# A change to a kernel

A Trainium2 kernel in raw Bass. Each change is traced through the code before it is run; then its result is given, and at the end why.

## The inputs

From the reference program:

~~~python
D_MODEL = 1024
BATCH = 1
SEQ = 256
DEPTH = 2
A_HEADS = 4
A_KEY_DIM = 128
A_VAL_DIM = 128
A_KEY_WIDTH = A_HEADS * A_KEY_DIM
A_WIDTH = A_HEADS * A_VAL_DIM
HGRN_CHUNK = 64
B_WIDTH = D_MODEL - A_WIDTH
B_BLOCKS = 8
B_BLOCK_DIM = B_WIDTH // B_BLOCKS
B_CONV = 4
RG_C = 8.0
C_HEADS = 16
C_HEAD_DIM = D_MODEL // C_HEADS
Q_BLOCK = 128
D_FF = 2816
FFN_CONV = 3
EPS = 1e-6
N_EVEN = (DEPTH + 1) // 2
N_ODD = DEPTH // 2
EVEN_SIZES = (A_KEY_WIDTH, A_KEY_WIDTH, A_WIDTH, A_WIDTH, B_WIDTH, B_WIDTH)
EVEN_IN = sum(EVEN_SIZES)
ODD_SIZES = (D_MODEL, D_MODEL, D_MODEL, C_HEADS)
ODD_IN = sum(ODD_SIZES)
N_MIXERS = 2
N_EVEN_2 = (DEPTH + 1) // 2
N_ODD_2 = DEPTH // 2
MLA_HEADS = 16
QK_NOPE = 64
QK_ROPE = 32
V_DIM = 64
Q_LORA = 384
KV_LORA = 256
MLA_IN = Q_LORA + KV_LORA + QK_ROPE
ROPE_THETA = 10000.0
NEG_INF = -1e30
S5_GROUP = 16
S5_GROUPS = D_MODEL // S5_GROUP
S5_STATE = 64
DT_MIN = 0.001
DT_MAX = 0.1
N_EXPERTS = 8
TOP_K = 2
D_FF_EXPERT = 3584
def setup_inputs(seed=0):
    out = dict(first_inputs(seed))
    for name, value in second_inputs(seed + 1).items():
        if name != "x":
            out[name + "_2"] = value
    return out
def setup_inputs(seed=0):
    import zlib
    import numpy as np
    out = dict(_drawn_inputs(seed))
    spreads = {}
    factors = {'hgrn_lb_logits': 4.924,
     'rg_ba': 8.0,
     'rg_bx': 8.0,
     'ffn_conv_b': 3.364,
     'mix_norm_2': 2.893,
     'mla_q_norm_2': 8.0,
     'mla_kv_norm_2': 5.224,
     's5_lambda_re_2': 64.0,
     's5_lambda_im_2': 26.824,
     's5_log_dt_2': 39.2,
     's5_b_re_2': 59.384,
     's5_b_im_2': 50.248,
     's5_c_re_2': 29.936,
     's5_c_im_2': 51.24,
     'ffn_norm_2': 3.825}
    for name, (base, spread) in spreads.items():
        noise = np.random.default_rng([zlib.crc32(name.encode()), seed]).standard_normal(out[name].shape)
        drawn = base * np.exp(spread * noise) if base else spread * noise
        out[name] = __import__('jax').numpy.asarray(drawn.astype(out[name].dtype))
    for name, factor in factors.items():
        out[name] = (out[name] * factor).astype(out[name].dtype)
    return out
~~~

## The kernel

This version passes the check below. Parts that the changes do not touch are left out, as marked.

~~~python
from contextlib import ExitStack
import numpy as np
import concourse.bass as bass
from concourse import mybir
P = 128
T = 256
D = 1024
KD = D // P
HEADS = 16
HD = D // HEADS
ROPE = 32
EPS = 1e-6
# ... lines 13 to 36 left out
CAP = 88
# ... lines 38 to 44 left out
TURN_B = float(np.float32(np.floor((2 * np.pi - TURN_A) * 2.0**21) / 2.0**21))
TURN_C = float(np.float32(2 * np.pi - TURN_A - TURN_B))
INV_TURN = float(np.float32(1 / (2 * np.pi)))
# ... lines 48 to 130 left out
def build_program(nc, a):
    ctx = ExitStack()
    with ctx:
# ... lines 134 to 156 left out
        tiny = sb("tiny", [P, 24, 8])
        idx = sb("idx", [P, 2, 8], mybir.dt.uint32)
        col = sb("col", [P, 32])
        crowded = sb("crowded", [P, 1], mybir.dt.int32)
        pos_i = sb("pos_i", [1, T], mybir.dt.int32)
        rows_in = nc.dram_tensor("rows_in", (EXPERTS * T, D), F32, kind="Internal").ap()
        rows_out = nc.dram_tensor("rows_out", ((EXPERTS + 2) * CAP, D), F32, kind="Internal").ap()
# ... lines 164 to 168 left out
        before = cst[:, CST["before"]:CST["before"] + P]
# ... lines 170 to 194 left out
        def y_sum(d):
            return ps[:, d // 5, d % 5 * CAP:d % 5 * CAP + CAP]
        def pair(f, k):
            return ps[:, 4 + f % 2 * 2 + k, 0:T]
        def gate_up(f, k):
            return ps[:, 4 + f % 2, k * CAP:(k + 1) * CAP]
# ... lines 201 to 229 left out
        act_own, dve_own = sem("act_own"), sem("dve_own")
# ... lines 231 to 310 left out
        xg = part(12, 3)[:, 0:KD * CAP].rearrange("p (a n) -> p a n", a=KD)
        first_picks = [part(i)[:, 0:2 * CAP].rearrange("p (g n) -> p g n", g=2) for i in (22, 23)]
        ye = part(18, 4)[0:CAP]
        weighted = part(17)[:, 0:2 * CAP].rearrange("p (g n) -> p g n", g=2)
        place = part(23)[0:CAP]
        ysum = part(26, 3)[:, 0:KD * CAP].rearrange("p (a n) -> p a n", a=KD)
# ... lines 317 to 332 left out
        (LMAX, LD0, LD1, LD2, LSUM, LREC, LB, OML, SPA, SPE, SPL, SPM, SP4, SP8, LG0, LG1, MX0, MX1,
         IX0, IX1, CB0, CB1, GA, GB) = range(24)
        scale_of = {"fox": 1.0, "mla": float(np.float32((HD + ROPE) ** -0.5))}
# ... lines 336 to 349 left out
        xl = lead[0][0:CAP, 2 * D:3 * D]
# ... lines 351 to 353 left out
        no_rows = mixT[0:CAP, 0:4].rearrange("p a n -> p (a n)")
# ... lines 355 to 432 left out
        def _(pool):
# ... lines 434 to 438 left out
            for e in range(EXPERTS):
                pool.dma_start(rows_in[e * T:e * T + CAP, :], no_rows).then_inc(mo["scattered"], 16)
            for e in range(EXPERTS - 1, EXPERTS + 2):
                pool.dma_start(rows_out[e * CAP:(e + 1) * CAP, :], no_rows
# ... lines 443 to 451 left out
            def load(e):
                if e > 2:
                    pool.wait_ge(mo["loaded"], 16 * (e - 2))
                pool.dma_start(xl, rows_in[e * T:e * T + CAP, :]).then_inc(mo["loaded"], 16)
# ... lines 456 to 464 left out
            for e in range(EXPERTS - 1):
# ... lines 466 to 469 left out
                pool.dma_start(rows_out[e * CAP:(e + 1) * CAP, :], ye).then_inc(mo["ystored"], 16)
# ... lines 471 to 478 left out
        def _(act):
# ... lines 480 to 709 left out
            def s5_parameters(k):
# ... lines 711 to 718 left out
                act.activation(s5p[:, COS], s5p[:, ABS], ACT.Sin, scale=-1.0,
                               bias=float(np.pi / 2)).then_inc(s5["trig"], 1)
            def mla():
# ... lines 722 to 729 left out
                act.activation(cos, mag_, ACT.Sin, scale=-1.0, bias=float(np.pi / 2)
# ... lines 731 to 746 left out
            def s5_mixer():
# ... lines 748 to 755 left out
                def sincos(q):
# ... lines 757 to 761 left out
                    act.activation(scs[q % 2], scs[q % 2], ACT.Sin, scale=-TWO_PI_SAFE,
                                   bias=float(np.pi / 2)).then_inc(s5["sincos"], 1)
# ... lines 764 to 816 left out
            def experts_gathered():
                with act.Fori(0, EXPERTS * FE_TILES // 4) as i:
                    for j in range(4):
                        n = i * 4 + (FT0["moe"] + j)
                        act.wait_ge(up_ready, 2 * n + 2)
                        act.activation(gbuf[j][:, 0:CAP], gate_up(j, 0), ACT.Silu
                                       ).then_inc(gate_act, 1)
            def experts():
                act.wait_ge(mo["flag"], 1)
                with act.If(act.value_load(crowded[0:1, 0:1], min_val=0, max_val=1) == 1):
# ... lines 827 to 837 left out
                with act.Else():
# ... lines 839 to 841 left out
                    act.activation(ysum[:, 5:8], ps[:, 1, 0:3 * CAP].rearrange("p (a n) -> p a n", a=3),
# ... lines 843 to 845 left out
                    act.activation(ye[:, 512:1024], ps[0:CAP, 3, :], ACT.Copy
# ... lines 847 to 911 left out
        def _(pe):
# ... lines 913 to 946 left out
            def linear(phase, src, ready, first, some=None, ring=WORK, bank0=4):
                tiles, k = LINEAR[phase]
                per = UNIT_TILES if k == KD else tiles
                for i in some or range(tiles):
# ... lines 951 to 962 left out
                    if i % per == per - 1 or i == tiles - 1:
                        pe.wait_ge(tile_ready, n + 1)
                        pe.sem_inc(slot_free, 1)
# ... lines 966 to 976 left out
            def feed_forward(phase):
# ... lines 978 to 1026 left out
                pe.sem_inc(slot_free, 1)
            def dense_seven(phase):
# ... lines 1029 to 1097 left out
                pe.sem_inc(slot_free, 1)
            def hgrn_rglru():
                tiles = LINEAR["even_in"][0]
                def project(i):
# ... lines 1102 to 1115 left out
                    if i % UNIT_TILES == UNIT_TILES - 1 or i == tiles - 1:
                        pe.wait_ge(tile_ready, i + 1)
                        pe.sem_inc(slot_free, 1)
# ... lines 1119 to 1265 left out
            def values(phase, src, k, n0):
                units = len(phase_units(phase))
                for half in range(2):
# ... lines 1269 to 1277 left out
                    if units == 2 or half == 1:
                        pe.wait_ge(at["vtile"], n0 + 2 * half + 2)
                        pe.sem_inc(slot_free, 1)
# ... lines 1281 to 1341 left out
            def s5_mixer():
# ... lines 1343 to 1376 left out
                def glu(i, chunks):
# ... lines 1378 to 1389 left out
                    if chunks[-1] == KD - 1:
                        m.then_inc(tile_ready, 1)
                        if i % UNIT_TILES == UNIT_TILES - 1 or i == 2 * KD - 1:
                            pe.wait_ge(tile_ready, n + 1)
                            pe.sem_inc(slot_free, 1)
# ... lines 1395 to 1486 left out
            def experts_dense():
                pe.sem_inc(mo["gathered"], 2 * EXPERTS)
# ... lines 1489 to 1534 left out
                pe.sem_inc(acc_ready, KD)
# ... lines 1536 to 1541 left out
            def experts_gathered():
                def gather(e):
                    pe.wait_ge(mo["pick"], 2 * e + 2)
                    for b in range(2):
                        for k in range(4):
                            c = 4 * b + k
                            for g in range(2):
                                for s in range(0, P, STRIP):
                                    m = pe.matmul(ps[s:s + STRIP, 2 * e + b, k * CAP:(k + 1) * CAP],
# ... lines 1551 to 1554 left out
                def turn_rows(loads):
                    pe.wait_ge(mo["loaded"], loads)
                    for b in range(2):
                        for k in range(4):
                            for s in range(0, P, STRIP):
                                o = (4 * b + k) * P + s
                                m = pe.matmul(ps[s:s + STRIP, 2 + b, k * CAP:(k + 1) * CAP],
                                              xl[:, o:o + STRIP], ident[0:CAP, 0:CAP],
                                              start=True, stop=True, skip_group_check=True)
                        m.then_inc(mo["gathered"], 1)
                def turn_sums(copies, bank0=6):
                    pe.wait_ge(mo["yetaken"], copies)
                    for d in range(KD):
                        m = pe.transpose(ps[0:CAP, bank0 + d // 4, d % 4 * P:d % 4 * P + P],
# ... lines 1569 to 1571 left out
                def turn_place():
                    pe.wait_ge(mo["weighted"], 2)
                    for g in range(2):
                        m = pe.transpose(ps[0:CAP, 2, g * P:(g + 1) * P], weighted[:, g], ident)
# ... lines 1576 to 1596 left out
                def down(j, loads, hids):
# ... lines 1598 to 1603 left out
                    for d in range(KD):
                        for s in range(0, P, STRIP):
                            o = d * P + s
                            m = pe.matmul(y_sum(d)[s:s + STRIP], w[:, o:o + STRIP],
                                          hid[j][:, 0:CAP], start=False, stop=False,
# ... lines 1609 to 1657 left out
            def experts():
                pe.sem_inc(moe_free, RING)
# ... lines 1660 to 1663 left out
                with pe.If(pe.value_load(crowded[0:1, 0:1], min_val=0, max_val=1) == 0):
# ... lines 1665 to 1667 left out
            pe.sem_inc(slot_free, SLOTS)
# ... lines 1669 to 1704 left out
        def _(dve):
            own = Order(dve, dve_own)
# ... lines 1707 to 2173 left out
                    dve.wait_ge(s5["bu"], q + 1)
                    own.mark(dve.tensor_tensor(E, ur, sin_, ALU.mult))
                    own.mark(dve.tensor_tensor(B, ui, sin_, ALU.mult))
                    dve.wait_ge(s5["sincos"], 2 * q + 2)
                    own.mark(dve.tensor_tensor(C, ui, cos_, ALU.mult))
                    dve.tensor_tensor(A, ur, cos_, ALU.mult).then_inc(s5["rotated"], 1)
                    if q + 1 < KD:
                        if q:
                            dve.wait_ge(s5["state"], q)
                        turns(q + 1)
                    own.wait()
                    if q + 1 < KD:
                        phase(q + 1)
                    own.mark(dve.tensor_tensor(flat(C), flat(C), flat(E), ALU.subtract))
                    dve.wait_ge(s5["rotated"], q + 1)
                    own.mark(dve.tensor_tensor(flat(A), flat(A), flat(B), ALU.add))
                    own.wait()
                    for src, dst in ((A, B), (C, E)):
                        for j in range(4):
                            own.mark(dve.tensor_tensor_scan(
                                dst[:, j],
                                s5p[:, MAG2, 4 * q + j:4 * q + j + 1].to_broadcast([P, PAIRS]),
                                src[:, j], 0.0, ALU.mult, ALU.add))
                    if q:
                        skip(q - 1)
                    own.wait()
                    dve.tensor_tensor(flat(A), flat(B), flat(cos_), ALU.mult)
                    own.mark(dve.scalar_tensor_tensor(out=flat(C), in0=flat(E), scalar=-1.0,
                                                      in1=flat(sin_), op0=ALU.mult, op1=ALU.mult))
                    own.wait()
                    dve.scalar_tensor_tensor(out=flat(B), in0=flat(B), scalar=-1.0,
                                             in1=flat(sin_), op0=ALU.mult, op1=ALU.mult)
                    dve.scalar_tensor_tensor(out=flat(E), in0=flat(E), scalar=-1.0,
                                             in1=flat(cos_), op0=ALU.mult, op1=ALU.mult
                                             ).then_inc(s5["state"], 1)
                skip(KD - 1)
                dve.tensor_tensor(wr[:, :, :], wr[:, :, :], v("ffn_norm", 8, KD).rearrange(
                    "p (c o) -> p c o", o=1).to_broadcast([P, KD, EXPERTS]), ALU.mult
                    ).then_inc(rt["weights"], 1)
                dve.wait_ge(rt["weights"], 1)
                for c in range(KD):
                    dve.wait_ge(tile_taken, TILE0["s5_glu"] + 2 * c + 2)
                    step(dve.tensor_tensor(mixT[:, c], mixT[:, c], sq[:, c], ALU.mult))
                    dve.tensor_tensor(xT[:, c], xT[:, c], mixT[:, c], ALU.add).then_inc(x_ready, 1)
            def skip(q):
                dve.wait_ge(s5["y"], q + 1)
                dve.scalar_tensor_tensor(out=sq[:, q], in0=proj[:, q], scalar=v("s5_d", q),
                                         in1=ps[:, q % 2, 0:T], op0=ALU.mult, op1=ALU.add
                                         ).then_inc(s5["ysum"], 1)
            def router():
                dve.wait_ge(rt["logits"], 1)
                ix = tiny[:, IX0:IX0 + 2, :]
                lg = [col[:, 8 + 8 * g:16 + 8 * g] for g in range(2)]
                dve.tensor_copy(col[:, 8:24], ps[:, 2, 0:16]).then_inc(rt["sums"], 1)
                dve.wait_ge(rt["sums"], 1)
                for g in range(2):
                    own.mark(dve.max(tiny[:, MX0 + g, :], lg[g]))
                own.wait()
                for g in range(2):
                    own.mark(dve.max_index(idx[:, g, :], tiny[:, MX0 + g, :], lg[g]))
                own.wait()
                step(dve.tensor_copy(ix, idx[:, :, :]))
                for g in range(2):
                    own.mark(dve.tensor_scalar(tiny[:, LD0 + g, :], iota8, tiny[:, IX0 + g, 1:2], None,
                                               ALU.is_equal))
                own.wait()
                for g in range(2):
                    dve.scalar_tensor_tensor(out=sel[:, g], in0=iota8, scalar=tiny[:, IX0 + g, 0:1],
                                             in1=tiny[:, LD0 + g, :], op0=ALU.is_equal, op1=ALU.add
                                             ).then_inc(mo["sel"], 1)
                dve.wait_ge(rt["root"], 2)
                step(dve.reciprocal(col[:, 2:4], col[:, 0:2]))
                for g in range(2):
                    dve.tensor_scalar(tiny[:, GA, g:g + 1], tiny[:, MX0 + g, 1:2],
                                      tiny[:, MX0 + g, 0:1], col[:, 2 + g:3 + g], ALU.subtract,
                                      ALU.mult).then_inc(rt["diff"], 1)
                dve.wait_ge(mo["sel"], 2)
                dve.wait_ge(mo["pos"], 1)
                own.mark(dve.tensor_reduce(tiny[:, LMAX, 0:1], ps[:, 3, 16:24], AX.X, ALU.max))
                own.mark(dve.scalar_tensor_tensor(
# ... lines 2254 to 2260 stand in the diff
                picks(0)
                picks(1)
                dve.wait_ge(rt["exp"], 1)
                step(dve.tensor_scalar(tiny[:, GB, 0:2], tiny[:, GA, 0:2], 1.0, None, ALU.add))
                step(dve.reciprocal(tiny[:, GB, 0:2], tiny[:, GB, 0:2]))
                step(dve.tensor_tensor(tiny[:, GA, 0:2], tiny[:, GA, 0:2], tiny[:, GB, 0:2],
                                       ALU.mult))
                for g in range(2):
                    own.mark(dve.tensor_scalar(tiny[:, LG0 + g, :], iota8, tiny[:, IX0 + g, 0:1],
                                               tiny[:, GB, g:g + 1], ALU.is_equal, ALU.mult))
                    own.mark(dve.tensor_scalar(tiny[:, LD0 + g, :], iota8, tiny[:, IX0 + g, 1:2],
                                               tiny[:, GA, g:g + 1], ALU.is_equal, ALU.mult))
                own.wait()
                for g in range(2):
                    dve.tensor_tensor(tiny[:, CB0 + g, :], tiny[:, LG0 + g, :], tiny[:, LD0 + g, :],
                                      ALU.add).then_inc(rt["comb"], 1)
                dve.wait_ge(rt["comb"], 2)
                slot_rows()
            def slot_rows():
                for g in range(2):
                    for k in range(2):
                        own.mark(dve.scalar_tensor_tensor(
                            out=where[:, 2 * g + k, :], in0=iota8, scalar=tiny[:, IX0 + g, k:k + 1],
                            in1=posm[:, g], op0=ALU.is_equal, op1=ALU.mult))
                own.wait()
                step(dve.tensor_reduce(where[:, 4, 0:4], where[:, 0:4, :], AX.X, ALU.add))
                for at_, rows in ((0, T), (4, CAP)):
                    own.mark(dve.scalar_tensor_tensor(
                        out=where[:, 5, at_:at_ + 4].rearrange("p (g k) -> p g k", g=2),
                        in0=tiny[:, IX0:IX0 + 2, 0:2], scalar=float(rows),
                        in1=where[:, 4, 0:4].rearrange("p (g k) -> p g k", g=2),
                        op0=ALU.mult, op1=ALU.add))
                own.wait()
                dve.tensor_copy(idx[:, 0, :], where[:, 5, :]).then_inc(mo["rows"], 1)
            def picks(e):
                count = cst[:, CST["time"] + T // 2:CST["time"] + T // 2 + CAP]
                for g in range(2):
                    dve.tensor_scalar(first_picks[e][:, g], count, posm[:, g, e:e + 1], col[:, 2 + g:3 + g],
                                      ALU.is_equal, ALU.mult).then_inc(mo["pick"], 1)
            def final_norm():
                for g in range(2):
                    dve.wait_ge(fin["root"], g + 1)
                    step(dve.reciprocal(col[:, 6 + g:7 + g], col[:, 4 + g:5 + g]))
                    for half in range(2):
                        dve.scalar_tensor_tensor(
                            out=tokens(2 * g + half), in0=tokens(2 * g + half),
                            scalar=col[:, 6 + g:7 + g], in1=gain_row[:, half * 512:(half + 1) * 512],
                            op0=ALU.mult, op1=ALU.mult).then_inc(out_taken, 1)
            def experts_gathered():
                count = cst[:, CST["time"] + T // 2:CST["time"] + T // 2 + CAP]
                def take_input(e):
                    for b in range(2):
                        dve.wait_ge(mo["gathered"], 2 * e + b + 1)
                        dve.tensor_tensor(
                            xg[:, 4 * b:4 * b + 4],
                            ps[:, (2 if e else 0) + b, 0:4 * CAP].rearrange("p (c n) -> p c n", c=4),
                            v("ffn_norm", 8 + 4 * b, 4).rearrange("p (c o) -> p c o", o=1
                                                                  ).to_broadcast([P, 4, CAP]),
                            ALU.mult).then_inc(mo["xready"], 1)
                def weights(e):
                    for g in range(2):
                        dve.tensor_scalar(weighted[:, g], count, posm[:, g, e:e + 1],
                                          tiny[:, CB0 + g, e:e + 1], ALU.is_equal, ALU.mult
                                          ).then_inc(mo["weighted"], 1)
                def hidden(e, f):
                    n = e * FE_TILES + FT0["moe"] + f
                    dve.wait_ge(gate_act, n + 1)
                    dve.tensor_tensor(hid[f % 4][:, 0:CAP], gbuf[f % 4][:, 0:CAP],
                                      gate_up(f, 1), ALU.mult).then_inc(hid_ready, 1)
                def take_sums(e):
                    dve.wait_ge(moe_free, RING + (e + 1) * FE_TILES)
                    for d, n in ((0, 5), (5, 3))[0:1 if e == EXPERTS - 1 else 2]:
                        dve.tensor_copy(ysum[:, d:d + n], ps[:, d // 5, 0:n * CAP].rearrange(
                            "p (a n) -> p a n", a=n)).then_inc(mo["yetaken"], 1)
                def take_turned(e):
                    if e:
                        dve.wait_ge(mo["ystored"], 16 * e)
                    for b in range(1 if e == EXPERTS - 1 else 2):
                        dve.wait_ge(mo["yturned"], 2 * e + b + 1)
                        dve.tensor_copy(ye[:, b * 512:(b + 1) * 512],
                                        ps[0:CAP, (2 if e == EXPERTS - 1 else 6) + b, :]
                                        ).then_inc(mo["yeready"], 1)
                def add(n, bank):
                    dve.wait_ge(mo["spread"], n + 1)
                    return dve.tensor_tensor(tokens(n), tokens(n), ps[:, bank, :], ALU.add)
                def add_returned(n):
                    g, k = divmod(n, 2)
                    step(dve.scalar_tensor_tensor(
                        out=tok[:, g], in0=returned[:, n], scalar=tiny[:, (GB, GA)[k], g:g + 1],
                        in1=tok[:, g] if k else vtok[:, g], op0=ALU.mult, op1=ALU.add))
                take_input(0)
                dve.wait_ge(mo["htaken"], 4)
                for e in range(EXPERTS):
                    for f in range(FE_TILES):
                        if f % RING == 0 and f < FE_TILES - RING:
                            if f == 0:
                                dve.wait_ge(mo["xready"], 2 * GROUPS * e + 2)
                            dve.sem_inc(mo["xready"], 2)
                        if f == FE_TILES - 1 and e < EXPERTS - 1:
                            dve.wait_ge(up_ready, 2 * (e * FE_TILES + FT0["moe"] + f) + 2)
                            take_input(e + 1)
                        hidden(e, f)
                        if e == 0 and f in (RING, RING + 1):
                            g = f - RING
                            dve.wait_ge(moe_free, RING + RING)
                            dve.tensor_scalar(hrow[:, g], vtok[:, g], col[:, 2 + g:3 + g], None,
                                              ALU.mult).then_inc(mo["rows"], 1)
                        if e and f == 0:
                            take_turned(e - 1)
                        if e == EXPERTS - 2 and f == WEIGHTED_AT:
                            weights(e + 1)
                        if e == EXPERTS - 1 and f == 1:
                            dve.wait_ge(mo["pturned"], 1)
                            dve.tensor_copy(place, ps[0:CAP, 2, 0:T]).then_inc(mo["place"], 1)
                        if e == EXPERTS - 1 and RETURN_AT <= f < RETURN_AT + 4:
                            if f == RETURN_AT:
                                dve.wait_ge(mo["returned"], 16 * 4)
                            add_returned(f - RETURN_AT)
                    take_sums(e)
                take_turned(EXPERTS - 1)
                for n in range(4):
                    add(n, 4 + n).then_inc(fin["tokens"], 1)
            def experts():
# ... lines 2384 to 2389 stand in the diff
                    dve.wait_ge(rt["taken"], 4)
                    feed_forward("moe", False)
                    add_accumulated(3)
                    dve.wait_ge(out_turned, 2)
                    for n in range(4):
                        dve.tensor_copy(tokens(n), ps[:, 2 * (n % 2) + n // 2, :]
                                        ).then_inc(fin["tokens"], 1)
                with dve.Else():
                    experts_gathered()
            for g in range(2):
                dve.wait_ge(lead_act, g + 1)
                step(dve.reciprocal(col[:, 2 + g:3 + g], col[:, g:g + 1]))
                for some in ((slice(0, D),), (slice(0, D // 2), slice(D // 2, D)))[g]:
                    dve.tensor_scalar(vtok[:, g, some], xin[:, g, some], col[:, 2 + g:3 + g], None,
                                      ALU.mult).then_inc(lead_dve, 1)
            dve.wait_ge(small_loaded, 16 * 2)
            for c in range(KD):
                dve.wait_ge(x_turned, c // 2 * 2 + 2)
                dve.tensor_scalar(hT[:, c], acc(c), v("norm_gains", c), None, ALU.mult
                                  ).then_inc(h_ready, 1)
            own.mark(dve.tensor_tensor(tiny[:, LMAX, 0:4], v("lb_logits", 0, 4), v("lb_logits", 4, 4),
                                       ALU.max))
            own.wait()
            step(dve.tensor_tensor(tiny[:, LMAX, 0:4], tiny[:, LMAX, 0:4], v("lb_logits", 8, 4),
                                   ALU.max))
            for r in range(3):
                dve.tensor_tensor(tiny[:, LD0 + r, 0:4], v("lb_logits", 4 * r, 4),
                                  tiny[:, LMAX, 0:4], ALU.subtract).then_inc(lead_dve, 1)
            dve.wait_ge(lead_act, 3)
            step(dve.tensor_tensor(tiny[:, LSUM, 0:4], tiny[:, LD0, 0:4], tiny[:, LD1, 0:4], ALU.add))
            step(dve.tensor_tensor(tiny[:, LSUM, 0:4], tiny[:, LSUM, 0:4], tiny[:, LD2, 0:4],
                                   ALU.add))
            step(dve.reciprocal(tiny[:, LREC, 0:4], tiny[:, LSUM, 0:4]))
            step(dve.tensor_tensor(tiny[:, LB, 0:4], tiny[:, LD0, 0:4], tiny[:, LREC, 0:4], ALU.mult))
            step(dve.tensor_scalar(tiny[:, OML, 0:4], tiny[:, LB, 0:4], -1.0, 1.0, ALU.mult, ALU.add))
            step(dve.tensor_scalar(tiny[:, SPM, 0:4], v("rg_lambda", 0, 4), -1.0, 0.0, ALU.mult,
                                   ALU.max))
            dve.wait_ge(lead_act, 4)
            step(dve.tensor_tensor(tiny[:, SPM, 0:4], tiny[:, SPM, 0:4], tiny[:, SPL, 0:4], ALU.add))
            dve.tensor_scalar(tiny[:, SP4, 0:4], tiny[:, SPM, 0:4], RG_C / 2, None, ALU.mult
                              ).then_inc(rg["rate"], 1)
            dve.tensor_scalar(tiny[:, SP8, 0:4], tiny[:, SPM, 0:4], -RG_C, None, ALU.mult
                              ).then_inc(rg["rate"], 1)
            for c in range(KD):
                dve.wait_ge(x_turned, KD + c // 2 * 2 + 2)
                dve.tensor_copy(xT[:, c], acc(c)).then_inc(x_ready, 1)
            dve.wait_ge(cleared, 2)
            hgrn_rglru()
            dve.wait_ge(mix_ready, mix0["even_out"] + KD)
            weight_sums("ffn0", 0, 0)
            weight_sums("ffn0", 0, 1)
            post_norm("n1", 8)
            input_sums("ffn0")
            dense_seven("ffn0", True)
            post_norm("n3", 24, acc)
            fox()
            dve.wait_ge(mix_ready, mix0["odd_out"] + KD)
            weight_sums("ffn1", 0, 0)
            weight_sums("ffn1", 0, 1)
            post_norm("n5", 40)
            input_sums("ffn1")
            dense_seven("ffn1", True)
            post_norm("n7", 56, acc)
            mla()
            dense_seven("ffn2", False)
            add_accumulated(2)
            s5_mixer()
            router()
            dve.wait_ge(mo["flag"], 1)
            experts()
            final_norm()
def weight_tiles(w):
    k, n = w.shape
    return w.reshape(k // P, P, n // P, P).transpose(1, 2, 0, 3)
def linear_units(w, sizes):
    flat = weight_tiles(w).reshape(P, -1)
    out, at = np.zeros((len(sizes), P, max(sizes)), w.dtype), 0
    for i, n in enumerate(sizes):
        out[i, :, :n] = flat[:, at:at + n]
        at += n
# ... lines 2470 to 2574 left out
~~~

## The check

Each version is built for the chip and then run in the instruction-level simulator with its race detector on. The run must end, and the outputs must be finite and agree with the reference within bounds. A version can fail by a data race, a semaphore race, a deadlock, NaN or inf, wrong values, a read of memory that it has not written, or a refusal by the build. The simulator fills memory that was never written with NaN and refuses most reads of bytes that still belong to an earlier tile.

## Change 1, to the kernel above

~~~diff
--- before.py
+++ after.py
@@ -2254,7 +2254,7 @@
                     out=posm[:].rearrange("p g n -> p (g n)"), in0=ps[:, 3, 0:16], scalar=1.0,
                     in1=sel[:].rearrange("p g n -> p (g n)"), op0=ALU.add, op1=ALU.mult))
                 own.wait()
-                dve.tensor_scalar(crowded[:, :], tiny[:, LMAX, 0:1], float(CAP), None, ALU.is_gt
+                dve.tensor_scalar(crowded[:, :], tiny[:, LMAX, 0:1], 10.0, None, ALU.is_gt
                                   ).then_inc(mo["flag"], 1)
                 dve.tensor_scalar(posm[:], posm[:], -1.0, None, ALU.add).then_inc(mo["posm"], 2)
                 dve.wait_ge(mo["posm"], 2)
@@ -2384,6 +2384,7 @@
                 with dve.If(dve.value_load(crowded[0:1, 0:1], min_val=0, max_val=1) == 1):
                     dve.sem_inc(mo["rows"], 2)
                     dve.sem_inc(mo["yeready"], 2 * EXPERTS)
+                    dve.sem_inc(dve_own, 4)
                     for g in range(2):
                         dve.tensor_scalar(mixd[g], ident, col[:, 2 + g:3 + g], None, ALU.mult
                                           ).then_inc(rt["diag"], 1)
~~~

### Trace

1. Hunk one: the scalar compared with `tiny[:, LMAX, 0:1]` goes from `float(CAP)` = 88 to 10.0; output `crowded` [P, 1] int32, increment `mo["flag"]` unchanged. Hunk two: in the DVE branch taken when `crowded` is 1, `dve.sem_inc(dve_own, 4)` is added. No buffer, bank, shape or index changes.

2. Which branch now runs? `own.mark(dve.tensor_reduce(tiny[:, LMAX, 0:1], ps[:, 3, 16:24], AX.X, ALU.max))` takes a maximum over eight values, and the old comparison with CAP makes them tokens per expert. 256 tokens with TOP_K = 2 give 512 choices over 8 experts, a mean of 64, so the maximum is at least 64. It exceeds 10 on any routing, so the flag is 1. The preceding version could also run gathered, at a maximum of 64 to 88. An immediate of 10.0 is an ordinary fp32 scalar. The dense branch is certain here.

3. Do the engines agree on the branch? ACT tests `crowded == 1`, PE tests `== 0` for gathered, DVE tests `== 1`. ACT and DVE print `wait_ge(mo["flag"], 1)` first; PE's lines 1660 to 1663 are left out. The byte read is the same `crowded[0:1, 0:1]`, and only the value changed, so the order before the read is as before.

4. What does `dve_own` count? `own = Order(dve, dve_own)` keeps a target while the code is built; `mark` adds an increment and `wait` waits for the target. The class is left out, but the use fits one increment per mark. Both branches are traced, while only one runs. Which marks sit in the Else branch? In `experts_gathered`, `take_input`, `weights`, `hidden`, `take_sums`, `take_turned` and `add` use other semaphores. Only `add_returned` has `step(...)`, called when `RETURN_AT <= f < RETURN_AT + 4`, for n = 0, 1, 2, 3: four marks.

5. After the branch, `final_norm` runs `step(dve.reciprocal(col[:, 6 + g:7 + g], ...))` for g = 0, 1. With N the count before the branch, its targets are N + 5 and N + 6. On the dense side without the new line the semaphore would reach N + 1 only, so DVE would wait for ever. With it: N + 4, then N + 5 and N + 6. The amount is exact.

6. Might `feed_forward("moe", False)` or `add_accumulated(3)` hold own marks, making the early +4 meet their waits? Their bodies are left out. With m marks there, the gathered branch's first step would wait for N + m + 1 having only N + 1, and no compensation is printed in the Else branch. If the earlier run took the gathered branch, m is 0. The threshold of 88 does not prove that on its own, but had dense run, `final_norm` would have lacked four increments and hung. The version passed, so gathered ran, and m = 0.

7. Can the added increment overtake a pending mark? A `sem_inc` is sequencer work, and the Trainium skill warns that such an increment does not signal completion of earlier engine work. The last marks before it are the two in `slot_rows`, closed by `own.wait()`; the following `tensor_copy` signals `mo["rows"]`. No own mark is in flight, and later waits have higher targets that need a real mark.

8. Other compensation on the dense side: `mo["rows"]` gets 2, matching the two `hrow` increments; `mo["yeready"]` gets 16, covering gathered's 15; PE adds 16 to `mo["gathered"]`, matching eight experts times two. Pool can therefore advance. `fin["tokens"]` gets four increments in both branches. PE's `acc_ready` is raised by KD.

9. Do Pool's transfers collide with dense work? Pool still loads `xl` in `lead[0]`, stores `ye` in `part(18, 4)`, and fetches the returned rows. With `yeready` raised early, stores may read those parts while dense work proceeds. The dense buffers and Pool's remaining waits are left out, so this stays open; no printed line writes `ye` in the dense branch. `ye` holds whatever an earlier phase left there. Its rows do not reach dense tokens, which come from `ps[:, 2 * (n % 2) + n // 2, :]`.

10. Values: the dense branch scales by `col[:, 2 + g:3 + g]` and sums all experts with combination weights; gathering is not needed. Nothing printed limits it to counts above 88.

11. The one certain hang of the dense branch is closed by the exact +4. The riskiest remaining access is Pool's `ye` store beside dense work, which no printed line either orders or makes conflicting. The forecast is a pass, with a data race as the main alternative.

Verdict before the run: it passes the check (chance of passing: 64 in 100).

### Result

The version passed the check.

## Why change 1 passed

A near version deadlocked:

~~~text
DeadlockException: Deadlock detected!
simulate(): machine quiescent with 10 timeline(s) still parked — deadlock:
  Core 0: DVE waits for an instruction of its own.
  The program has branches, so an instruction said to be still to come may never run.
  Core 0: DVE is stuck at I-14358 (TensorScalarPtr, kernel.py:2305): dve_own (Sem136) is 832 and must be >= 836. DVE I-14361 (Reciprocal, kernel.py:2303) would add 1, but comes 2 instructions after this wait, on the same engine.
[cut]
~~~

From that version to this one:

~~~diff
--- before.py
+++ after.py
@@ -2385,4 +2385,5 @@
                     dve.sem_inc(mo["rows"], 2)
                     dve.sem_inc(mo["yeready"], 2 * EXPERTS)
+                    dve.sem_inc(dve_own, 4)
                     for g in range(2):
                         dve.tensor_scalar(mixd[g], ident, col[:, 2 + g:3 + g], None, ALU.mult
~~~

`own` keeps a running target while the program is built, and marks built in either branch raise it, but only one branch runs. This rule comes from the printed branches and the message; the `Order` class is left out. With the threshold at 10.0 the run takes the dense branch. The gathered branch's own marks are the four `step` calls in `add_returned`, for n = 0 to 3, so in the dense branch `dve_own` would fall 4 behind the target. The place that breaks is `final_norm`, whose first `step(dve.reciprocal(col[:, 6 + g:7 + g], ...))` waits for the full count. `dve.sem_inc(dve_own, 4)` keeps it right.

The near version differs only by that line. Its message gives 832 against 836, a gap of 4. The stuck TensorScalarPtr is likely the `scalar_tensor_tensor` after the first reciprocal, and the Reciprocal I-14361, 2 instructions later, likely belongs to g = 1.

The early increment is safe here: the last own marks before it, in `slot_rows`, are closed by `own.wait()`. In the kernel before the change the gathered branch ran the four marks itself. That follows from its pass, since a dense run would have hung.

The trace in hindsight. Step 5 decided it: N + 1 against N + 5 matches the message's 832 against 836, with N = 831. Step 4's four marks, step 8's 16 against 15 for `yeready` and step 2's mean of 64 recount correctly. Steps 4 and 5 inferred `Order` from its use; step 2 inferred that the reduced columns are counts, and the near version's hang confirms that the dense branch ran. Step 6's m = 0 rests on the earlier pass; the gap of 4 would be the same for any m. The open doubt of step 9, Pool's `ye` stores beside dense work, rested on left-out lines. The race detector reported nothing for this run, which does not settle a chip.

To carry over. When a change sends a run down another branch, count the increments that the branch not taken makes of any semaphore whose target is kept at build time across both, and compare that count with any compensating increment before the first wait whose target includes them.
